# A change to a kernel

A Trainium2 kernel in Tile. Each change is traced through the code before it is run; then its result is given, and at the end why.

## The inputs

From the reference program:

~~~python
D_MODEL = 1024
BATCH = 1
SEQ = 256
DEPTH = 1
D_MIX = D_MODEL
ATT_HEADS = 8
ATT_KV_HEADS = 2
ATT_HEAD_DIM = D_MIX // 16
ATT_WIDTH = ATT_HEADS * ATT_HEAD_DIM
ATT_KV_WIDTH = ATT_KV_HEADS * ATT_HEAD_DIM
WINDOW = 128
MLSTM_HEADS = 4
MLSTM_WIDTH = D_MIX - ATT_WIDTH
MLSTM_HEAD_DIM = MLSTM_WIDTH // MLSTM_HEADS
MLSTM_CHUNK = 64
QK_CONV_WIDTH = 4
IN_COLS = ATT_WIDTH + 2 * ATT_KV_WIDTH + 4 * MLSTM_WIDTH + 2 * MLSTM_HEADS
X_HEADS = 4
X_HEAD_DIM = D_MODEL // X_HEADS
MEM_LEN = 256
D_FF = 2816
FFN_CONV_WIDTH = 3
RMS_EPS = 1e-6
NEG_BIG = -1e30
DEPTH_2 = 2
CHUNK = 64
N_A = max(1, DEPTH_2 // 2)
N_B = DEPTH_2 - N_A
GDN_HEADS = 8
GDN_HEAD_DIM = 128
GDN_WIDTH = GDN_HEADS * GDN_HEAD_DIM
CONV_WIDTH = 4
SB_HEADS = 16
SB_HEAD_DIM = 64
SB_WIDTH = SB_HEADS * SB_HEAD_DIM
Q_BLOCK = 128
EPS = 1e-6
_drawn_inputs = setup_inputs
def setup_inputs(seed=0):
    out = dict(first_inputs(seed))
    for name, value in second_inputs(seed + 1).items():
        if name != "x":
            out[name + "_2"] = value
    return out
def setup_inputs(seed=0):
    import zlib
    import numpy as np
    out = dict(_drawn_inputs(seed))
    spreads = {}
    factors = {'norm_mix_g': 6.434,
     'conv_qk_b': 8.0,
     'attn_sinks': 4.001,
     'norm_xattn_g': 8.0,
     'norm_mem_g': 8.0,
     'norm_ffn_g': 3.789,
     'conv_ffn_b': 5.439,
     'norm_final_g': 2.83,
     'norm_g_2': 8.0,
     'b_ada_2': 2.899,
     'a_log_a_2': 3.215,
     'o_gain_a_2': 8.0,
     'kv_norm_g_2': 8.0,
     'b_ada_kv_2': 8.0,
     'k_gain_2': 8.0,
     'q_gain_b_2': 8.0}
    for name, (base, spread) in spreads.items():
        noise = np.random.default_rng([zlib.crc32(name.encode()), seed]).standard_normal(out[name].shape)
        drawn = base * np.exp(spread * noise) if base else spread * noise
        out[name] = jnp.asarray(drawn.astype(out[name].dtype))
    for name, factor in factors.items():
        out[name] = (out[name] * factor).astype(out[name].dtype)
    return out
~~~

## The kernel

This version passes the check below. Parts that the changes do not touch are left out, as marked.

~~~python
import math
from contextlib import ExitStack
import numpy as np
import concourse.bass as bass
import concourse.tile as tile
from concourse import mybir
from concourse._compat import with_exitstack
F32 = mybir.dt.float32
F32R = mybir.dt.float32r
BF16 = mybir.dt.bfloat16
AF = mybir.ActivationFunctionType
ALU = mybir.AluOpType
AX = mybir.AxisListType
PSUM = bass.MemoryType.PSUM
P = 128
T = 256
D = 1024
KT = 8
# ... lines 19 to 28 left out
def _layout(inp):
# ... lines 30 to 35 left out
    w_main = np.concatenate([w_in[:, :512][:, perm], w_in[:, 512:2816]], axis=1)
    a["w_in"] = _chunks(w_main)
    a["wg_m"] = np.ascontiguousarray(w_in[:, 2816:2824].reshape(KT, P, 8).transpose(1, 0, 2))
    w_out = i["w_out"][0]
    a["w_out"] = _chunks(np.concatenate([w_out[:512][perm], w_out[512:]], axis=0))
    a["wq"] = _chunks(i["wq_x"][0])
    a["wkv"] = _chunks(i["wkv_x"][0])
    a["wo"] = _chunks(i["wo_x"][0])
    up = i["w_up"][0]
    up = np.stack([up[:, :DFF].reshape(D, 22, P), up[:, DFF:].reshape(D, 22, P)], axis=2)
    a["w_up"] = _chunks(np.ascontiguousarray(up.reshape(D, 2 * DFF)))
    a["w_down"] = np.ascontiguousarray(
# ... lines 48 to 54 stand in the diff
    a["w_in_a"] = _chunks(np.ascontiguousarray(w_a[:, :4096]))
    a["wg_a"] = np.ascontiguousarray(w_a[:, 4096:].reshape(KT, P, 16).transpose(1, 0, 2))
    a["w_out_a"] = _chunks(i["w_out_a_2"][0])
    a["w_kv"] = _chunks(i["w_kv_2"])
    a["w_in_b"] = _chunks(i["w_in_b_2"][0])
    a["w_out_b"] = _chunks(i["w_out_b_2"][0])
    vec = []
    pos = 0
    def put(name, arr):
        nonlocal pos
        vec.append(np.asarray(arr, np.float32))
# ... lines 66 to 91 left out
    put("a_log", np.tile(i["a_log_a_2"][0][None], (P, 1)))
# ... lines 93 to 102 left out
    def tput(name, arr):
        nonlocal pos2
        tab.append(np.asarray(arr, np.float32).reshape(P, -1))
        n = tab[-1].shape[1]
        _VEC[name] = (pos2, pos2 + n)
        pos2 += n
    tput("ident", np.eye(P))
    tput("ones", np.ones((P, P)))
    tput("bones", (r // 64 == c // 64))
    own = np.where(r >= c, r - c, 1e32)
    prev = np.where(c > r, r + P - c, 1e32)
    tput("dist", np.concatenate([own, prev, own], axis=1))
    tput("le", np.concatenate([(r <= c), np.ones((P, P))], axis=1))
    tput("gt", (r > c))
    tput("nge", -1.0 * (r >= c))
    tput("nones", -np.ones((P, P)))
# ... lines 119 to 126 stand in the diff
    tput("ohc", ohc)
    tput("mgt", np.where(r > c, NEG, 0.0))
    tput("mge", np.where(r >= c, NEG, 0.0))
    a["tab"] = np.ascontiguousarray(np.concatenate(tab, axis=1))
    return a
@with_exitstack
def body(ctx: ExitStack, tc: tile.TileContext, a, out, dbg=None):
    nc = tc.nc
    cp = ctx.enter_context(tc.tile_pool(name="cp", bufs=1))
    wp = ctx.enter_context(tc.tile_pool(name="wp", bufs=3))
    bp = ctx.enter_context(tc.tile_pool(name="bp", bufs=11))
    sp = ctx.enter_context(tc.tile_pool(name="sp", bufs=3))
    pm = ctx.enter_context(tc.tile_pool(name="pm", bufs=3, space=PSUM))
    pq = ctx.enter_context(tc.tile_pool(name="pq", bufs=5, space=PSUM))
    uid = [0]
    def nm(s):
        uid[0] += 1
        return f"{s}{uid[0]}"
    def big(dt=F32, shape=(P, KT, T)):
        return bp.tile(list(shape), dt, tag="big", name=nm("big"))
    def psm():
# ... lines 148 to 160 stand in the diff
    vec = cp.tile(list(a["vec"].shape), F32, name="vec")
    tab = cp.tile(list(a["tab"].shape), F32, name="tab")
    xT = big()
    memT = big()
# ... lines 165 to 171 stand in the diff
    def vr(name):
        s, e = _VEC[name]
        return vec[:, s:e]
    def tb(name, j=0, n=P):
        s = _VEC[name][0]
        return tab[:, s + j * n:s + (j + 1) * n]
    ident = tb("ident")
    ones = tb("ones")
    onec = ones[:, 0:1]
    mk16 = cp.tile([P, 3, P], BF16, name="mk16")
# ... lines 182 to 190 stand in the diff
        for s in (slice(0, h), slice(h, kt)):
            m = s.stop - s.start
            hi = wp.tile([P, m, n], F32R, tag="whi", name=nm("whi"), bufs=4)
            lo = wp.tile([P, m, n], F32R, tag="wlo", name=nm("wlo"), bufs=4)
            S.activation(hi, raw[:, s, :], AF.Copy)
            V.tensor_tensor(lo, raw[:, s, :], hi.bitcast(F32), op=ALU.subtract)
            out += [(hi[:, k, :], lo[:, k, :]) for k in range(m)]
        return out
    def split(src, hi, lo):
        S.activation(hi, src, AF.Copy)
        V.tensor_tensor(lo, src, hi.bitcast(F32), op=ALU.subtract)
    def proj(src, hh, n=2):
        wt = weights(src, KT, n * P)
        ps = psm()
        for k in range(KT):
            whi, wlo = wt[k]
            for m in range(n):
                ms = slice(m * P, (m + 1) * P)
                mm(ps[:, m, :], lhsT=whi[:, ms], rhs=hh[0][:, k, :],
                   start=(k == 0 and m == 0), stop=False, skip_group_check=True)
                mm(ps[:, m, :], lhsT=whi[:, ms], rhs=hh[1][:, k, :],
                   start=False, stop=False, skip_group_check=True)
                mm(ps[:, m, :], lhsT=wlo[:, ms], rhs=hh[0][:, k, :],
                   start=False, stop=(k == KT - 1), skip_group_check=True)
        return ps
    def proj_tok(src, hh):
        wt = weights(src, KT, T)
        ps = psm()
        for k in range(KT):
            whi, wlo = wt[k]
            for t in range(2):
                q = slice(t * P, (t + 1) * P)
                mm(ps[:, t, :], lhsT=hh[0][:, k, q], rhs=whi,
                   start=(k == 0 and t == 0), stop=False, skip_group_check=True)
                mm(ps[:, t, :], lhsT=hh[0][:, k, q], rhs=wlo,
                   start=False, stop=False, skip_group_check=True)
                mm(ps[:, t, :], lhsT=hh[1][:, k, q], rhs=whi,
                   start=False, stop=(k == KT - 1), skip_group_check=True)
        return ps
    def rstd(ss, n, shape=(P, T), tag=None, bufs=1):
        w = int(np.prod(shape[1:]))
        own = None if w in GEN else "rstd%d" % w
# ... lines 233 to 250 stand in the diff
        for k in range(KT):
            t = sm((P, T))
            V.tensor_scalar(t, x[:, k, :], vc(g, k), None, op0=ALU.mult)
            split(t, hi[:, k, :], lo[:, k, :])
        return hi, lo
    def bc2(ap):
# ... lines 257 to 291 stand in the diff
        ps = proj(a["wkv"][c], hm)
        V.tensor_tensor(kxT[:, 2 * c:2 * c + 2, :], ps, bc2(rm), op=ALU.mult)
    ssx = sumsq(xT)
    rx = rstd(ssx, D, tag="rs", bufs=2)
    hx = (big(F32R), big(F32R))
    for k in range(KT):
        t = sm((P, T))
        V.scalar_tensor_tensor(t, xT[:, k, :], vc("g_mix", k), rx, op0=ALU.mult, op1=ALU.mult)
        split(t, hx[0][:, k, :], hx[1][:, k, :])
    m1 = big()
    aqT, akT = m1[:, 0:4, :], m1[:, 4, :]
    av = m1[:, 5, :].rearrange("p (t n) -> p t n", t=2)
    mqk = big()
    m2 = big()
    mv = m2[:, 0:4, :].rearrange("p (t c) n -> p t (c n)", t=2)
    sg = m2[:, 4:8, :]
    for c in range(2):
        ps = proj(a["w_in"][c], hx)
        S.activation(aqT[:, 2 * c:2 * c + 2, :], ps, AF.Copy)
    wt = weights(a["w_in"][2], KT, T)
    ps = psm()
    pv = psq((P, 2, P))
    for k in range(KT):
        whi, wlo = wt[k]
        for i, (w, h) in enumerate(((whi, 0), (whi, 1), (wlo, 0))):
            mm(ps[:, 0, :], lhsT=w[:, 0:P], rhs=hx[h][:, k, :],
               start=(k == 0 and i == 0), stop=(k == KT - 1 and i == 2))
        for t in range(2):
            for i, (w, h) in enumerate(((whi, 0), (wlo, 0), (whi, 1))):
                mm(pv[:, t, :], lhsT=hx[h][:, k, t * P:(t + 1) * P], rhs=w[:, P:2 * P],
                   start=(k == 0 and i == 0 and t == 0), stop=(k == KT - 1 and i == 2),
                   skip_group_check=True)
    S.activation(akT, ps[:, 0, :], AF.Copy)
    S.activation(av, pv, AF.Copy)
    gw = cp.tile([P, KT, 8], F32, name="gw")
    nc.scalar.dma_start(out=gw, in_=a["wg_m"])
# ... lines 328 to 335 stand in the diff
            S.activation(y, ps, AF.Identity, scale=vc(names + str(taps - 1), j), bias=vc(bias, j))
        for s in range(1, taps):
            V.scalar_tensor_tensor(y[:, s:], ps[:, :T - s], vc(names + str(taps - 1 - s), j),
                                   y[:, s:], op0=ALU.mult, op1=ALU.add)
        return y
    for c in range(4):
# ... lines 342 to 354 stand in the diff
            for i, (w, h) in enumerate(((gwh, 0), (gwh, 1), (gwl, 0))):
                mm(pif[:, g, :], lhsT=w[:, k, g * 4:g * 4 + 4], rhs=hx[h][:, k, :],
                   start=(k == 0 and i == 0), stop=(k == KT - 1 and i == 2))
    rows_ = big()
    gi, gf, ge, gB, gG, gm = (rows_[0:4, i, :] for i in range(6))
    gA, gn, rd = gi, gf, ge
    one4 = ones[0:4, 0:1].to_broadcast([4, T])
# ... lines 362 to 375 stand in the diff
        PE.transpose(pac[:, t, :], gA[:, t * P:(t + 1) * P], ident[0:4, 0:4])
    acol = sm((P, 2, 4), "acol")
    V.tensor_copy(acol, pac)
    cat = (big(F32R), big(F32R))
    mx = sm((P, 8, 2), "mx")
    nmx = sm((P, 8, 2), "nmx")
    es = sm((P, 8, 2), "es")
    den = sm((P, 8, 2), "den")
    tscs = [big(F32, (P, 4, 384)) for _ in range(2)]
    tsc = [tscs[h // 4][:, h % 4, :] for h in range(8)]
    for h in range(8):
        j, b = h % 4, (h // 4) * 64
        bs = slice(b, b + 64)
        pss = psq((P, 384))
        mm(pss[:, 0:P], lhsT=aqT[bs, j, 0:P], rhs=akT[bs, 0:P], start=True, stop=True)
        mm(pss[:, P:384], lhsT=aqT[bs, j, P:T], rhs=akT[bs, :], start=True, stop=True)
        V.scalar_tensor_tensor(tsc[h], tb("dist", 0, 384), -8.0 * 2.0 ** -(h + 1), pss,
                               op0=ALU.mult, op1=ALU.add)
        V.tensor_reduce(mx[:, h, 0:1], tsc[h][:, 0:P], axis=AX.X, op=ALU.max)
        V.tensor_reduce(mx[:, h, 1:2], tsc[h][:, P:384], axis=AX.X, op=ALU.max)
    sk = vr("sinks").unsqueeze(2).to_broadcast([P, 8, 2])
# ... lines 397 to 406 stand in the diff
    pos = {}
    for h in [0, 4, 1, 5, 2, 6, 3, 7]:
        j, b = h % 4, (h // 4) * 64
        bs = slice(b, b + 64)
        for n, q in ((0, slice(0, P)), (1, slice(P, 384))):
            V.tensor_scalar(tsc[h][:, q], tsc[h][:, q], den[:, h, n:n + 1], None, op0=ALU.mult)
        pt = psq((P, 384))
        for q in range(3):
            PE.transpose(pt[:, q * P:(q + 1) * P], tsc[h][:, q * P:(q + 1) * P], ident)
        pT = sm((P, 384))
        S.activation(pT, pt, AF.Copy)
        if b == 0:
            pos[j] = psq((P, T))
        po = pos[j]
        mm(po[bs, :], lhsT=av[:, 0, bs], rhs=pT[:, 0:T], start=True, stop=False)
        mm(po[bs, P:T], lhsT=av[:, 1, bs], rhs=pT[:, T:384], start=False, stop=True)
        if b:
            split(po, cat[0][:, j, :], cat[1][:, j, :])
    def onehot(h):
        o = sm((16, P), "oh", bufs=3)
        G.tensor_copy(o, ident[0:16, h:h + 1].to_broadcast([16, P]))
        return o
    pd = psq((4, T))
    for h in range(4):
        pe = psq((P, 384))
        oh = onehot(h)[0:4]
        mm(pe[:, 0:T], lhsT=oh, rhs=gn, start=True, stop=False, skip_group_check=True)
        mm(pe[:, T:384], lhsT=oh, rhs=gn[:, P:T], start=False, stop=False, skip_group_check=True)
# ... lines 435 to 442 stand in the diff
        s2 = sm((P, 384))
        V.scalar_tensor_tensor(s2, pss, 128.0 ** -0.5, W, op0=ALU.mult, op1=ALU.mult)
        pn = psq((P, T))
        hs = slice(h * P, (h + 1) * P)
        mm(pn, lhsT=mv[:, 0, hs], rhs=s2[:, 0:T], start=True, stop=False)
        mm(pn[:, P:T], lhsT=mv[:, 1, hs], rhs=s2[:, T:384], start=False, stop=True)
        oc = tb("ohc", h, 4)
        mm(pd, lhsT=oc, rhs=s2[:, 0:T], start=(h == 0), stop=False)
        mm(pd[:, P:T], lhsT=oc, rhs=s2[:, T:384], start=False, stop=(h == 3))
        V.tensor_tensor(sg[:, h, :], pn, sg[:, h, :], op=ALU.mult)
    S.activation(rd, pd, AF.Abs)
    V.tensor_tensor(rd, rd, gm, op=ALU.max)
    V.reciprocal(rd, rd)
    for h in range(4):
        pb = psq((P, T))
        mm(pb, lhsT=onehot(h)[0:4], rhs=rd, start=True, stop=True)
        t2 = sm((P, T))
        V.tensor_tensor(t2, sg[:, h, :], pb, op=ALU.mult)
        split(t2, cat[0][:, 4 + h, :], cat[1][:, 4 + h, :])
    for c in range(4):
        ps = proj_tok(a["wkv"][4 + c], hm)
        for t in range(2):
            V.tensor_scalar(vx[:, t, c * T:(c + 1) * T], ps[:, t, :], rmc[:, t:t + 1], None, op0=ALU.mult)
    def residual(src, hh, x):
        xn = big()
        for c in range(4):
            ps = proj(src[c], hh)
            V.tensor_tensor(xn[:, 2 * c:2 * c + 2, :], ps, x[:, 2 * c:2 * c + 2, :], op=ALU.add)
# ... lines 471 to 476 stand in the diff
    for c in range(4):
        ps = proj(a["wq"][c], hq)
        V.tensor_tensor(qxT[:, 2 * c:2 * c + 2, :], ps, bc2(rq), op=ALU.mult)
    cat2 = (big(F32R), big(F32R))
    for h in range(4):
        PT = sm((P, 2, T))
        for n in range(2):
            q = slice(n * P, (n + 1) * P)
            pss = psq((P, T))
            for d in range(2):
                mm(pss, lhsT=qxT[:, 2 * h + d, q], rhs=kxT[:, 2 * h + d, :], start=(d == 0), stop=(d == 1))
            m1 = sm((P, 3), "xm", bufs=3)
# ... lines 489 to 495 stand in the diff
            for m in range(2):
                PE.transpose(pt[:, m, :], p[:, m * P:(m + 1) * P], ident)
            S.activation(PT[:, :, q], pt, AF.Copy)
        for d in range(2):
            po = psq((P, T))
            cs = slice(h * 256 + d * P, h * 256 + (d + 1) * P)
            for m in range(2):
                mm(po, lhsT=vx[:, m, cs], rhs=PT[:, m, :], start=(m == 0), stop=(m == 1))
# ... lines 504 to 509 stand in the diff
    ul = [big(F32R) for _ in range(3)]
    for m in range(22):
        ps = proj(a["w_up"][m], hf)
# ... lines 513 to 519 stand in the diff
    x3 = big()
    for m in range(8):
        ps = psm()
        n = 0
        for hf_ in range(2):
            wt = weights(a["w_down"][2 * m + hf_], 11, P)
            for k in range(11):
                whi, wlo = wt[k]
                kk = hf_ * 11 + k
                for w, u in ((whi, uh), (whi, ul), (wlo, uh)):
                    mm(ps[:, 0, :], lhsT=w, rhs=u[kk // 8][:, kk % 8, :], start=(n == 0), stop=(n == 65))
# ... lines 531 to 541 stand in the diff
        V.scalar_tensor_tensor(y0[:, k, :], x3[:, k, :], vc("g_fin", k), r3, op0=ALU.mult, op1=ALU.mult)
    dump("x1", y0)
    def modulated(x, r, mg, sh):
        hi, lo = big(F32R), big(F32R)
        for k in range(KT):
            t = sm((P, T))
            V.scalar_tensor_tensor(t, x[:, k, :], mg[:, k:k + 1], r, op0=ALU.mult, op1=ALU.mult)
            V.tensor_scalar(t, t, sh[:, k:k + 1], None, op0=ALU.add)
            split(t, hi[:, k, :], lo[:, k, :])
        return hi, lo
    ry = rstd(sumsq(y0), D, tag="rs", bufs=2)
    ha = modulated(y0, ry, mg0, sh0)
    gwa = cp.tile([P, KT, 16], F32, name="gwa")
    nc.scalar.dma_start(out=gwa, in_=a["wg_a"])
    gwah = cp.tile([P, KT, 16], F32R, name="gwah")
    gwal = cp.tile([P, KT, 16], F32R, name="gwal")
    split(gwa, gwah, gwal)
    pg = psq((P, 2, 16))
    for t in range(2):
        for k in range(KT):
            for i, (w, h) in enumerate(((gwah, 0), (gwal, 0), (gwah, 1))):
                mm(pg[:, t, :], lhsT=ha[h][:, k, t * P:(t + 1) * P], rhs=w[:, k, :],
                   start=(k == 0 and i == 0), stop=(k == KT - 1 and i == 2))
# ... lines 565 to 602 stand in the diff
    V.tensor_tensor(rows[:, :, 8:16], rn[:, :, 8:16], beta, op=ALU.mult)
    prow = psq((16, 2, P))
    for t in range(2):
        PE.transpose(prow[:, t, :], rows[:, t, :], ident)
    rowT = sm((16, T), "rowT")
    V.tensor_copy(rowT, prow)
    AT_ = [big(F32, (P, 4, 384)) for _ in range(2)]
# ... lines 610 to 633 stand in the diff
        pe = psq((P, 384))
        mm(pe[:, 0:T], lhsT=gt, rhs=g0[:, 0:T], start=True, stop=False, skip_group_check=True)
        mm(pe[:, P:T], lhsT=ones, rhs=g0[:, T:384], start=False, stop=False, skip_group_check=True)
        mm(pe[:, T:384], lhsT=gt, rhs=g0[:, T:384], start=False, stop=False, skip_group_check=True)
# ... lines 638 to 699 stand in the diff
        Y1 = Ys[(2 * h + 1) // GB][:, (2 * h + 1) % GB, :]
        pv = psq((P, 3, P))
        vn = sm((P, 3, P))
        mm(pv[:, 0, :], lhsT=Y0, rhs=bV[:, 0, h, :], start=True, stop=True)
        S.activation(vn[:, 0, :], pv[:, 0, :], AF.Copy)
        mm(pv[:, 1, :], lhsT=U[h][:, P:T], rhs=vn[:, 0, :], start=True, stop=True)
        V.tensor_tensor(vn[:, 1, :], bV[:, 1, h, :], pv[:, 1, :], op=ALU.subtract)
        mm(pv[:, 2, :], lhsT=Y1, rhs=vn[:, 1, :], start=True, stop=True)
        S.activation(vn[:, 2, :], pv[:, 2, :], AF.Copy)
        po = psq((P, T))
        mm(po, lhsT=vn[:, 0, :], rhs=AT[h][:, 0:T], start=True, stop=False)
        mm(po[:, P:T], lhsT=vn[:, 2, :], rhs=AT[h][:, T:384], start=False, stop=True)
        sq = sm((P, T))
        S.activation(sq, po, AF.Square)
        pr = psq((P, T))
        mm(pr, lhsT=ones, rhs=sq, start=True, stop=True)
        r = rstd(pr, 128.0)
        t1 = sm((P, T))
        V.scalar_tensor_tensor(t1, po, vc("o_gain"), r, op0=ALU.mult, op1=ALU.mult)
        V.tensor_tensor(t1, t1, zs[:, h, :], op=ALU.mult)
        split(t1, cat3[0][:, h, :], cat3[1][:, h, :])
    y1 = big()
    for c in range(4):
        ps = proj(a["w_out_a"][c], cat3)
        for m in range(2):
            k = 2 * c + m
# ... lines 726 to 747 stand in the diff
        for c in range(4):
            ps = proj(src[c], hh)
            sq = sm((P, 2, T))
            S.activation(sq, ps, AF.Square)
            pr = psq((P, 2, T))
            mm(pr, lhsT=bones, rhs=sq, start=True, stop=True)
            r = rstd(pr, 64.0, (P, 2, T))
            V.scalar_tensor_tensor(o[:, 2 * c:2 * c + 2, :], ps, vc(gain), r, op0=ALU.mult, op1=ALU.mult)
            if scale is not None:
                V.tensor_scalar(o[:, 2 * c:2 * c + 2, :], o[:, 2 * c:2 * c + 2, :], scale, None, op0=ALU.mult)
        return o
    kb_ = headnorm([a["w_kv"][c] for c in range(4)], hk, "k_gain", None)
    qb_ = headnorm([a["w_in_b"][c] for c in range(4)], hb, "q_gain", 0.125)
    vb = big(F32, (P, 2, D))
# ... lines 762 to 797 stand in the diff
        for m in range(2):
            k = 2 * c + m
            V.scalar_tensor_tensor(o[:, m, :], ps[:, m, :], gt1[:, k:k + 1], y1[:, k, :],
                                   op0=ALU.mult, op1=ALU.add)
        nc.sync.dma_start(out=out[:, 2 * c:2 * c + 2, :], in_=o)
def kernel(**inputs):
# ... lines 804 to 815 left out
~~~

## The check

Each version is built for the chip and then run in the instruction-level simulator with its race detector on. The run must end, and the outputs must be finite and agree with the reference within bounds. A version can fail by a data race, a semaphore race, a deadlock, NaN or inf, wrong values, a read of memory that it has not written, or a refusal by the build. The simulator fills memory that was never written with NaN and refuses most reads of bytes that still belong to an earlier tile. Tile gives a tile its slot at its first write; tiles of one tag take their slots in the order in which the code first writes them, while other ready work may be reordered; a deadlock over slots is found when the kernel is built.

## Change 1, to the kernel above

~~~diff
--- before.py
+++ after.py
@@ -48,7 +48,7 @@
         i["w_down"][0].reshape(2, 11, P, 8, P).transpose(3, 0, 2, 1, 4).reshape(16, P, 11, P))
     def ada(w):
         n = w.shape[1] // D
-        return w.reshape(4, 2, P, n, D).transpose(3, 0, 2, 1, 4)
+        return w.reshape(KT, P, n, D).transpose(2, 0, 1, 3)
     a["w_ada"] = np.ascontiguousarray(np.concatenate(
         [ada(i["w_ada_2"][0]), ada(i["w_ada_kv_2"]), ada(i["w_ada_2"][1])], axis=0))
     w_a = i["w_in_a_2"][0]
@@ -119,8 +119,10 @@
     lv = []
     for l in range(7):
         b = 1 << l
-        lv.append(((r // (2 * b)) == (c // (2 * b))) & ((r % (2 * b)) < b) & ((c % (2 * b)) >= b))
-    tput("lev", np.concatenate(lv, axis=1))
+        m = ((r // (2 * b)) == (c // (2 * b))) & ((r % (2 * b)) < b) & ((c % (2 * b)) >= b)
+        lv.append(m if l == 0 else m.T)
+    tput("lev0", lv[0])
+    tput("levT", np.concatenate(lv[1:], axis=1))
     ohc = np.zeros((P, 4, 4))
     for h in range(4):
         ohc[:, h, h] = 1.0
@@ -148,13 +150,30 @@
         return pm.tile([P, 2, T], F32, tag="pm", name=nm("pm"))
     def psq(shape=(P, 512)):
         return pq.tile(list(shape), F32, tag="pq", name=nm("pq"))
-    GEN = {256: ("s1", 9), 384: ("s15", 7), 512: ("s2", 5)}
+    GEN = {256: ("s1", 8), 384: ("s15", 6), 512: ("s2", 5)}
     def sm(shape, tag=None, dt=F32, bufs=1):
         if tag is None:
             tag, bufs = GEN[int(np.prod(shape[1:]))]
         return sp.tile(list(shape), dt, tag=tag, name=nm(tag), bufs=bufs)
     V, S, G, PE = nc.vector, nc.scalar, nc.gpsimd, nc.tensor
     mm = PE.matmul
+    SETS = {AF.Exp: "natural_log_exp_and_others", AF.Ln: "natural_log_exp_and_others",
+            AF.Silu: "silu_and_others", AF.Sigmoid: "sigmoid_and_others"}
+    phase = {"set": None, "load": None, "ops": []}
+    NOSYNC = mybir.DependencyInfo(mybir.DependencyClass.NoSync, mybir.DependencyReason.DATA)
+    def act(out, in_, func, **kw):
+        want = SETS.get(func)
+        if want is None:
+            return S.activation(out, in_, func, **kw)
+        if phase["set"] != want:
+            ld = S.preload_act_table_set(want)
+            for p in phase["ops"] or ([phase["load"]] if phase["load"] else []):
+                tc.add_manual_dep(ld.ins, p.ins.name, NOSYNC, reason="table order")
+            phase.update(set=want, load=ld, ops=[])
+        i = S.activation(out, in_, func, **kw)
+        tc.add_manual_dep(i.ins, phase["load"].ins.name, NOSYNC, reason="table order")
+        phase["ops"].append(i)
+        return i
     def dump(name, ap):
         if dbg is not None and name in dbg:
             nc.sync.dma_start(out=dbg[name], in_=ap)
@@ -165,7 +184,7 @@
     nc.sync.dma_start(out=memT, in_=a["memT"])
     nc.scalar.dma_start(out=vec, in_=a["vec"])
     nc.scalar.dma_start(out=tab, in_=a["tab"])
-    nc.sync.dma_start(out=xT, in_=a["xT"])
+    nc.scalar.dma_start(out=xT, in_=a["xT"])
     def vc(name, j=0):
         s = _VEC[name][0]
         return vec[:, s + j:s + j + 1]
@@ -182,9 +201,13 @@
     V.tensor_copy(mk16[:, 0, :], ident)
     V.tensor_copy(mk16[:, 1, :], tb("mgt"))
     V.tensor_copy(mk16[:, 2, :], tb("mge"))
+    tri = cp.tile([P, 2, P], F32R, name="tri")
+    V.tensor_copy(tri[:, 0, :], tb("nge"))
+    V.tensor_copy(tri[:, 1, :], tb("nones"))
+    nge, nones = tri[:, 0, :], tri[:, 1, :]
     id16, mgt16, mge16 = mk16[:, 0, :], mk16[:, 1, :], mk16[:, 2, :]
     def weights(src, kt, n):
-        raw = wp.tile([P, kt, n], F32, tag="raw", name=nm("raw"), bufs=4)
+        raw = wp.tile([P, kt, n], F32, tag="raw", name=nm("raw"), bufs=3)
         nc.sync.dma_start(out=raw, in_=src)
         h = (kt + 1) // 2
         out = []
@@ -233,18 +256,25 @@
         v, y, t = (sm(shape, own and own + x) for x in "vyt")
         r = sm(shape, tag, bufs=bufs) if tag else v
         V.tensor_scalar(v, ss, 1.0 / n, EPS, op0=ALU.mult, op1=ALU.add)
-        S.activation(y, v, AF.Ln)
-        S.activation(y, y, AF.Exp, scale=-0.5)
+        act(y, v, AF.Ln)
+        act(y, y, AF.Exp, scale=-0.5)
         V.tensor_tensor(t, y, y, op=ALU.mult)
         V.scalar_tensor_tensor(t, t, -0.5, v, op0=ALU.mult, op1=ALU.mult)
         V.scalar_tensor_tensor(r, t, 1.5, y, op0=ALU.add, op1=ALU.mult)
         return r
-    def sumsq(x, sq=None):
+    def sumsq(x):
         ss = psq((P, T))
-        for k in range(KT):
-            s = sm((P, T)) if sq is None else sq[:, k, :]
+        acc = sm((P, T), "ssacc", bufs=2)
+        G.tensor_tensor(acc, x[:, 0, :], x[:, 0, :], op=ALU.mult)
+        for k in range(1, KT - 2):
+            s = sm((P, T))
+            G.tensor_tensor(s, x[:, k, :], x[:, k, :], op=ALU.mult)
+            G.tensor_tensor(acc, acc, s, op=ALU.add)
+        mm(ss, lhsT=ones, rhs=acc, start=True, stop=False)
+        for k in (KT - 2, KT - 1):
+            s = sm((P, T))
             S.activation(s, x[:, k, :], AF.Square)
-            mm(ss, lhsT=ones, rhs=s, start=(k == 0), stop=(k == KT - 1))
+            mm(ss, lhsT=ones, rhs=s, start=False, stop=(k == KT - 1))
         return ss
     def gained(x, g):
         hi, lo = big(F32R), big(F32R)
@@ -257,35 +287,39 @@
         return ap.unsqueeze(1).to_broadcast([P, 2, T])
     def ada_gemv(i, bias):
         acc = sm((P, D), "acc")
-        for kk in range(4):
-            raw = wp.tile([P, 2, D], F32, tag="raw", name=nm("raw"), bufs=4)
-            nc.sync.dma_start(out=raw, in_=a["w_ada"][i, kk])
-            for q in range(2):
-                k = kk * 2 + q
-                if k == 0:
-                    V.tensor_scalar(acc, raw[:, q, :], cact[:, 0:1], None, op0=ALU.mult)
-                else:
-                    V.scalar_tensor_tensor(acc, raw[:, q, :], cact[:, k:k + 1], acc,
-                                           op0=ALU.mult, op1=ALU.add)
-        ps = psq((P, 8))
-        for j in range(8):
-            mm(ps[:, j:j + 1], lhsT=acc[:, j * P:(j + 1) * P], rhs=onec,
-               start=(j == 0), stop=True, skip_group_check=True)
+        for k in range(KT):
+            raw = acc if k == 0 else wp.tile([P, D], F32, tag="araw", name=nm("araw"), bufs=2)
+            nc.sync.dma_start(out=raw, in_=a["w_ada"][i, k])
+            G.tensor_tensor(raw, raw, cact[:, k:k + 1].to_broadcast([P, D]), op=ALU.mult)
+            if k:
+                G.tensor_tensor(acc, acc, raw, op=ALU.add)
         o = cp.tile([P, 8], F32, name=nm("mod"))
-        V.tensor_tensor(o, ps, bias, op=ALU.add)
+        for q in range(2):
+            pt = psq((P, 4, P))
+            for j in range(4):
+                PE.transpose(pt[:, j, :], acc[:, (4 * q + j) * P:(4 * q + j + 1) * P], ident)
+            V.tensor_reduce(o[:, 4 * q:4 * q + 4], pt, axis=AX.X, op=ALU.add)
+        V.tensor_tensor(o, o, bias, op=ALU.add)
         return o
     cact = cp.tile([P, 8], F32, name="cact")
-    S.activation(cact, vr("c"), AF.Silu)
-    sqm = big()
-    ssm = sumsq(memT, sqm)
+    act(cact, vr("c"), AF.Silu)
+    hm = gained(memT, "g_mem")
+    ssm = psq((P, T))
+    sa = sm((P, T), "ssacc", bufs=2)
+    for k in range(KT):
+        if k == 0:
+            S.activation(sa, memT[:, 0, :], AF.Square)
+        else:
+            t = sm((P, T))
+            S.activation(t, memT[:, k, :], AF.Square)
+            V.tensor_tensor(sa, sa, t, op=ALU.add)
+    mm(ssm, lhsT=ones, rhs=sa, start=True, stop=True)
     rm = rstd(ssm, D, tag="rs", bufs=2)
     pc = psq((P, 2))
     for t in range(2):
-        for k in range(KT):
-            mm(pc[:, t:t + 1], lhsT=sqm[:, k, t * P:(t + 1) * P], rhs=onec,
-               start=(k == 0), stop=(k == KT - 1))
+        mm(pc[:, t:t + 1], lhsT=sa[:, t * P:(t + 1) * P], rhs=onec, start=(t == 0), stop=True,
+           skip_group_check=True)
     rmc = rstd(pc, D, (P, 2), tag="rmc")
-    hm = gained(memT, "g_mem")
     kxT = big()
     vx = big(F32, (P, 2, D))
     for c in range(4):
@@ -328,8 +362,8 @@
     gwh = cp.tile([P, KT, 8], F32R, name="gwh")
     gwl = cp.tile([P, KT, 8], F32R, name="gwl")
     split(gw, gwh, gwl)
-    def conv(ps, taps, names, j, bias=None):
-        y = sm((P, T))
+    def conv(ps, taps, names, j, bias=None, out=None):
+        y = sm((P, T)) if out is None else out
         if bias is None:
             S.activation(y, ps, AF.Identity, scale=vc(names + str(taps - 1), j))
         else:
@@ -342,13 +376,13 @@
         ps = proj(a["w_in"][3 + c], hx)
         for m in range(2):
             y = conv(ps[:, m, :], 4, "cqk", 2 * c + m, "cqkb")
-            S.activation(mqk[:, 2 * c + m, :], y, AF.Silu)
+            act(mqk[:, 2 * c + m, :], y, AF.Silu)
     for c in range(2):
         ps = proj_tok(a["w_in"][7 + c], hx)
         S.activation(mv[:, :, c * T:(c + 1) * T], ps, AF.Copy)
     for c in range(2):
         ps = proj(a["w_in"][9 + c], hx)
-        S.activation(sg[:, 2 * c:2 * c + 2, :], ps, AF.Sigmoid)
+        act(sg[:, 2 * c:2 * c + 2, :], ps, AF.Sigmoid)
     pif = psq((4, 2, T))
     for g in range(2):
         for k in range(KT):
@@ -362,14 +396,14 @@
     V.tensor_scalar(gi, pif[:, 0, :], vc("b_g", 0)[0:4], None, op0=ALU.add)
     V.tensor_scalar(gf, pif[:, 1, :], vc("b_g", 1)[0:4], None, op0=ALU.add)
     S.activation(ge, gf, AF.Abs)
-    S.activation(ge, ge, AF.Exp, scale=-1.0)
-    S.activation(ge, ge, AF.Ln, bias=1.0)
+    act(ge, ge, AF.Exp, scale=-1.0)
+    act(ge, ge, AF.Ln, bias=1.0)
     V.scalar_tensor_tensor(ge, gf, 0.0, ge, op0=ALU.min, op1=ALU.subtract)
     V.tensor_tensor_scan(gB, one4, ge, 0.0, op0=ALU.mult, op1=ALU.add)
     V.tensor_tensor(gA, gi, gB, op=ALU.subtract)
     V.tensor_tensor_scan(gG, gA, gA, 0.0, op0=ALU.max, op1=ALU.max)
     V.tensor_tensor(gm, gB, gG, op=ALU.add)
-    S.activation(gm, gm, AF.Exp, scale=-1.0)
+    act(gm, gm, AF.Exp, scale=-1.0)
     V.tensor_scalar(gn, gG, -1.0, None, op0=ALU.mult)
     pac = psq((P, 2, 4))
     for t in range(2):
@@ -397,10 +431,10 @@
     V.scalar_tensor_tensor(nmx, mx, 0.125, sk, op0=ALU.mult, op1=ALU.max)
     V.tensor_tensor(es, sk, nmx, op=ALU.subtract)
     V.tensor_scalar(nmx, nmx, -1.0, None, op0=ALU.mult)
-    S.activation(es, es, AF.Exp)
+    act(es, es, AF.Exp)
     for h in range(8):
         for n, q in ((0, slice(0, P)), (1, slice(P, 384))):
-            S.activation(tsc[h][:, q], tsc[h][:, q], AF.Exp, scale=0.125,
+            act(tsc[h][:, q], tsc[h][:, q], AF.Exp, scale=0.125,
                          bias=nmx[:, h, n:n + 1], accum_out=den[:, h, n:n + 1])
     V.tensor_tensor(den, den, es, op=ALU.add)
     V.reciprocal(den, den)
@@ -435,8 +469,8 @@
         mm(pe[:, 0:P], lhsT=id16, rhs=mgt16, start=False, stop=False, skip_group_check=True)
         mm(pe[:, T:384], lhsT=id16, rhs=mgt16, start=False, stop=True, skip_group_check=True)
         W = sm((P, 384))
-        S.activation(W[:, 0:T], pe[:, 0:T], AF.Exp, bias=acol[:, 0, h:h + 1])
-        S.activation(W[:, T:384], pe[:, T:384], AF.Exp, bias=acol[:, 1, h:h + 1])
+        act(W[:, 0:T], pe[:, 0:T], AF.Exp, bias=acol[:, 0, h:h + 1])
+        act(W[:, T:384], pe[:, T:384], AF.Exp, bias=acol[:, 1, h:h + 1])
         pss = psq((P, 384))
         mm(pss[:, 0:T], lhsT=mqk[:, 4 + h, 0:P], rhs=mqk[:, h, :], start=True, stop=True)
         mm(pss[:, T:384], lhsT=mqk[:, 4 + h, P:T], rhs=mqk[:, h, P:T], start=True, stop=True)
@@ -471,6 +505,11 @@
         return xn
     x1 = residual(a["w_out"], cat, xT)
     dump("x_mix", x1)
+    sh0 = ada_gemv(0, vr("b_ada0")[:, 0:8])
+    sc0 = ada_gemv(1, vr("b_ada0")[:, 8:16])
+    gt0 = ada_gemv(2, vr("b_ada0")[:, 16:24])
+    mg0 = cp.tile([P, 8], F32, name="mg0")
+    V.scalar_tensor_tensor(mg0, sc0, 1.0, vr("g_a"), op0=ALU.add, op1=ALU.mult)
     hq = gained(x1, "g_x")
     rq = rstd(sumsq(x1), D, tag="rs", bufs=2)
     qxT = big()
@@ -489,7 +528,7 @@
             V.tensor_reduce(m1[:, 0:1], pss, axis=AX.X, op=ALU.max)
             V.tensor_scalar(m1[:, 0:1], m1[:, 0:1], -0.0625, None, op0=ALU.mult)
             p = sm((P, T))
-            S.activation(p, pss, AF.Exp, scale=0.0625, bias=m1[:, 0:1], accum_out=m1[:, 1:2])
+            act(p, pss, AF.Exp, scale=0.0625, bias=m1[:, 0:1], accum_out=m1[:, 1:2])
             V.reciprocal(m1[:, 2:3], m1[:, 1:2])
             V.tensor_scalar(p, p, m1[:, 2:3], None, op0=ALU.mult)
             pt = psq((P, 2, P))
@@ -504,6 +543,15 @@
             split(po, cat2[0][:, 2 * h + d, :], cat2[1][:, 2 * h + d, :])
     x2 = residual(a["wo"], cat2, x1)
     dump("x_xattn", x2)
+    shk = ada_gemv(3, vr("b_adakv")[:, 0:8])
+    sck = ada_gemv(4, vr("b_adakv")[:, 8:16])
+    sh1 = ada_gemv(5, vr("b_ada1")[:, 0:8])
+    sc1 = ada_gemv(6, vr("b_ada1")[:, 8:16])
+    gt1 = ada_gemv(7, vr("b_ada1")[:, 16:24])
+    mgk = cp.tile([P, 8], F32, name="mgk")
+    V.scalar_tensor_tensor(mgk, sck, 1.0, vr("g_kv"), op0=ALU.add, op1=ALU.mult)
+    mg1 = cp.tile([P, 8], F32, name="mg1")
+    V.scalar_tensor_tensor(mg1, sc1, 1.0, vr("g_b"), op0=ALU.add, op1=ALU.mult)
     hf = gained(x2, "g_ffn")
     rf = rstd(sumsq(x2), D, tag="rs", bufs=2)
     uh = [big(F32R) for _ in range(3)]
@@ -513,7 +561,7 @@
         p = sm((P, 2, T))
         V.tensor_tensor(p, ps, bc2(rf), op=ALU.mult)
         y = conv(p[:, 0, :], 3, "cff", m, "cffb")
-        S.activation(y, y, AF.Silu)
+        act(y, y, AF.Silu)
         t = sm((P, T))
         G.tensor_tensor(t, y, p[:, 1, :], op=ALU.mult)
         split(t, uh[m // 8][:, m % 8, :], ul[m // 8][:, m % 8, :])
@@ -531,11 +579,6 @@
                     n += 1
         V.tensor_tensor(x3[:, m, :], ps[:, 0, :], x2[:, m, :], op=ALU.add)
     dump("x_ffn", x3)
-    sh0 = ada_gemv(0, vr("b_ada0")[:, 0:8])
-    sc0 = ada_gemv(1, vr("b_ada0")[:, 8:16])
-    gt0 = ada_gemv(2, vr("b_ada0")[:, 16:24])
-    mg0 = cp.tile([P, 8], F32, name="mg0")
-    V.scalar_tensor_tensor(mg0, sc0, 1.0, vr("g_a"), op0=ALU.add, op1=ALU.mult)
     r3 = rstd(sumsq(x3), D, tag="rs", bufs=2)
     y0 = big()
     for k in range(KT):
@@ -565,38 +608,38 @@
     def gc(tag, n=8):
         return sm((P, 2, n), tag)
     beta, ga, gx_, gdec = gc("beta"), gc("ga"), gc("gx_"), gc("gdec")
-    S.activation(beta, pg[:, :, 0:8], AF.Exp, scale=-1.0)
+    act(beta, pg[:, :, 0:8], AF.Exp, scale=-1.0)
     V.tensor_scalar(beta, beta, 1.0, None, op0=ALU.add)
     V.reciprocal(beta, beta)
     dtb = vr("dt_b").unsqueeze(1).to_broadcast([P, 2, 8])
     V.tensor_tensor(ga, pg[:, :, 8:16], dtb, op=ALU.add)
     S.activation(gx_, ga, AF.Abs)
-    S.activation(gx_, gx_, AF.Exp, scale=-1.0)
-    S.activation(gx_, gx_, AF.Ln, bias=1.0)
+    act(gx_, gx_, AF.Exp, scale=-1.0)
+    act(gx_, gx_, AF.Ln, bias=1.0)
     V.scalar_tensor_tensor(ga, ga, 0.0, gx_, op0=ALU.max, op1=ALU.add)
     ea = sm((P, 8), "ea")
-    S.activation(ea, vr("a_log"), AF.Exp)
+    act(ea, vr("a_log"), AF.Exp)
     V.scalar_tensor_tensor(gdec, ga, -1.0, ea.unsqueeze(1).to_broadcast([P, 2, 8]),
                            op0=ALU.mult, op1=ALU.mult)
     qkv = [big(), big(), big()]
     pn = psq((P, 2, 16))
-    for c in range(12):
+    def qkv_chunk(c):
         ps = proj(a["w_in_a"][c], ha)
         for m in range(2):
             j = 2 * c + m
-            y = conv(ps[:, m, :], 4, "ca", j)
             d = qkv[j // 8][:, j % 8, :]
-            S.activation(d, y, AF.Silu)
+            conv(ps[:, m, :], 4, "ca", j, out=d)
             if j < 16:
+                act(d, d, AF.Silu)
                 sq = sm((P, T))
                 G.tensor_tensor(sq, d, d, op=ALU.mult)
                 for t in range(2):
                     mm(pn[:, t, j:j + 1], lhsT=sq[:, t * P:(t + 1) * P], rhs=onec,
-                       start=(t == 0 and j == 0), stop=True, skip_group_check=True)
-    zs = big()
-    for c in range(4):
-        ps = proj(a["w_in_a"][12 + c], ha)
-        S.activation(zs[:, 2 * c:2 * c + 2, :], ps, AF.Silu)
+                       start=(t == 0 and first[0]), stop=True, skip_group_check=True)
+                    first[0] = False
+    first = [True]
+    for c in (4, 5, 6, 7, 0, 1, 2, 3):
+        qkv_chunk(c)
     rn = rstd(pn, 1.0, (P, 2, 16), tag="rn")
     rows = gc("rows", 16)
     V.tensor_scalar(rows[:, :, 0:8], rn[:, :, 0:8], 128.0 ** -0.5, None, op0=ALU.mult)
@@ -610,24 +653,10 @@
     U_ = [big(F32, (P, 4, 384)) for _ in range(2)]
     AT = [AT_[h // 4][:, h % 4, :] for h in range(8)]
     U = [U_[h // 4][:, h % 4, :] for h in range(8)]
-    bV = big(F32, (P, 2, 8, P))
     le = tb("le", 0, 256)
     gt = tb("gt")
     for h in range(8):
-        qT, kT, vT = (qkv[i][:, h, :] for i in range(3))
-        pt = psq((P, 2, P))
-        for t in range(2):
-            PE.transpose(pt[:, t, :], vT[:, t * P:(t + 1) * P], ident)
-        for t in range(2):
-            S.activation(bV[:, t, h, :], pt[:, t, :], AF.Copy, scale=beta[:, t, h:h + 1])
-        kb = sm((P, T))
-        pb = psq((P, T))
-        mm(pb, lhsT=onehot(h), rhs=rowT, start=True, stop=True)
-        qn = sm((P, T))
-        V.tensor_tensor(qn, qT, pb, op=ALU.mult)
-        pb = psq((P, T))
-        mm(pb, lhsT=onehot(8 + h), rhs=rowT, start=True, stop=True)
-        V.tensor_tensor(kb, kT, pb, op=ALU.mult)
+        qT, kT = (qkv[i][:, h, :] for i in range(2))
         g0 = sm((P, 384))
         G.tensor_tensor(g0[:, 0:T], le, gdec[:, 0, h:h + 1].to_broadcast([P, T]), op=ALU.mult)
         G.tensor_tensor(g0[:, T:384], le[:, 0:P], gdec[:, 1, h:h + 1].to_broadcast([P, P]), op=ALU.mult)
@@ -638,62 +667,82 @@
         mm(pe[:, 0:P], lhsT=id16, rhs=mgt16, start=False, stop=False, skip_group_check=True)
         mm(pe[:, T:384], lhsT=id16, rhs=mgt16, start=False, stop=True, skip_group_check=True)
         dec = sm((P, 384))
-        S.activation(dec, pe, AF.Exp)
-        for src, dst in ((kb, U), (qn, AT)):
+        act(dec, pe, AF.Exp)
+        for dst, src, r0 in ((U, kT, 8), (AT, qT, 0)):
+            pb = psq((P, T))
+            mm(pb, lhsT=onehot(r0 + h), rhs=rowT, start=True, stop=True)
+            n = sm((P, T))
+            V.tensor_tensor(n, src, pb, op=ALU.mult)
             ps = psq((P, 384))
-            mm(ps[:, 0:T], lhsT=kT[:, 0:P], rhs=src, start=True, stop=True)
-            mm(ps[:, T:384], lhsT=kT[:, P:T], rhs=src[:, P:T], start=True, stop=True)
+            mm(ps[:, 0:T], lhsT=kT[:, 0:P], rhs=n, start=True, stop=True)
+            mm(ps[:, T:384], lhsT=kT[:, P:T], rhs=n[:, P:T], start=True, stop=True)
             V.scalar_tensor_tensor(dst[h][:, 0:T], ps[:, 0:T], rn[:, 0, 8 + h:9 + h], dec[:, 0:T],
                                    op0=ALU.mult, op1=ALU.mult)
             V.scalar_tensor_tensor(dst[h][:, T:384], ps[:, T:384], rn[:, 1, 8 + h:9 + h], dec[:, T:384],
                                    op0=ALU.mult, op1=ALU.mult)
+    for c in range(8, 12):
+        qkv_chunk(c)
+    act(qkv[2], qkv[2], AF.Silu)
+    bV = big(F32, (P, 2, 8, P))
+    for h in range(8):
+        pt = psq((P, 2, P))
+        for t in range(2):
+            PE.transpose(pt[:, t, :], qkv[2][:, h, t * P:(t + 1) * P], ident)
+        for t in range(2):
+            V.tensor_scalar(bV[:, t, h, :], pt[:, t, :], beta[:, t, h:h + 1], None, op0=ALU.mult)
     NG, GB = 4, 4
-    lev = [tb("lev", l) for l in range(7)]
-    blk = [(h, t) for h in range(8) for t in range(2)]
     X_, Y_ = big(F32, (P, NG, GB, P)), big(F32, (P, NG, GB, P))
     Xs = [X_[:, g] for g in range(NG)]
     Ys = [Y_[:, g] for g in range(NG)]
+    blk = [(h, t) for h in range(8) for t in range(2)]
     def ublk(i):
         h, t = blk[i]
         return U[h][:, 0:P] if t == 0 else U[h][:, T:384]
     for g in range(NG):
         for q in range(GB):
-            t = sm((P, P), "y1", bufs=2)
-            G.tensor_tensor(t, ublk(g * GB + q), lev[0], op=ALU.mult)
+            t = sm((P, P), "y1", bufs=1)
+            G.tensor_tensor(t, ublk(g * GB + q), tb("lev0"), op=ALU.mult)
             G.tensor_tensor(Ys[g][:, q, :], ident, t, op=ALU.subtract)
         px = psq((P, GB, P))
         for q in range(GB):
             PE.transpose(px[:, q, :], Ys[g][:, q, :], ident)
         S.activation(Xs[g], px, AF.Copy)
-    T2_ = [big(F32, (P, 4, GB, P)) for _ in range(3)]
-    for t in T2_:
-        G.memset(t, 0.0)
-    T2 = {(l, i): T2_[(l - 1) // 2][:, (l - 1) % 2 * 2 + i] for l in range(1, 7) for i in range(2)}
+    zs = big()
+    zc = [0]
+    def z_chunk():
+        c = zc[0]
+        if c < 4:
+            ps = proj(a["w_in_a"][12 + c], ha)
+            S.activation(zs[:, 2 * c:2 * c + 2, :], ps, AF.Copy)
+            zc[0] += 1
     for l in range(1, 7):
         b = 1 << l
+        mk = tb("levT", l - 1).unsqueeze(1).to_broadcast([P, GB, P])
+        t2s, pys, pxs = {}, {}, {}
         for g in range(NG):
-            W = sm((P, GB, P))
+            pt = psq((P, GB, P))
             for q in range(GB):
-                G.tensor_tensor(W[:, q, :], ublk(g * GB + q), lev[l], op=ALU.mult)
-            def fh(ap, half):
-                return ap.rearrange("p (n two b) -> p n two b", two=2, b=b)[:, :, half, :]
-            pt = psq((P, GB, 64))
+                mm(pt[:, q, :], lhsT=ublk(g * GB + q), rhs=Xs[g][:, q, :], start=True, stop=True)
+            t2s[g] = sm((P, GB, P))
+            V.tensor_tensor(t2s[g], pt, mk, op=ALU.mult)
+        for g in range(NG):
+            if l < 6:
+                px = psq((P, GB, P))
+                for q in range(GB):
+                    mm(px[:, q, :], lhsT=Ys[g][:, q, :], rhs=t2s[g][:, q, :], start=True, stop=True)
+                xv, pv = (v.rearrange("p g (n two b) -> p (g n) two b", two=2, b=b)[:, :, 0, :]
+                          for v in (Xs[g], px))
+            py = psq((P, GB, P))
             for q in range(GB):
-                mm(pt[:, q, :], lhsT=W[:, q, :], rhs=fh(Xs[g][:, q, :], 0), start=True, stop=True)
-            t2 = T2[l, g % 2]
-            S.activation(t2.rearrange("p g (n two b) -> p (g n) two b", two=2, b=b)[:, :, 0, :],
-                         pt.rearrange("p g (n b) -> p (g n) b", b=b), AF.Copy)
-            py = psq((P, GB, 64))
-            for q in range(GB):
-                mm(py[:, q, :], lhsT=t2[:, q, :], rhs=fh(Ys[g][:, q, :], 1), start=True, stop=True)
+                mm(py[:, q, :], lhsT=t2s[g][:, q, :], rhs=Ys[g][:, q, :], start=True, stop=True)
             if l < 6:
-                px = psq((P, GB, 64))
-                for q in range(GB):
-                    mm(px[:, q, :], lhsT=Ys[g][:, q, :], rhs=fh(t2[:, q, :], 0), start=True, stop=True)
-                xv = Xs[g].rearrange("p g (n two b) -> p (g n) two b", two=2, b=b)[:, :, 0, :]
-                V.tensor_tensor(xv, xv, px.rearrange("p g (n b) -> p (g n) b", b=b), op=ALU.subtract)
-            yv = Ys[g].rearrange("p g (n two b) -> p (g n) two b", two=2, b=b)[:, :, 1, :]
-            V.tensor_tensor(yv, yv, py.rearrange("p g (n b) -> p (g n) b", b=b), op=ALU.subtract)
+                V.tensor_tensor(xv, xv, pv, op=ALU.subtract)
+            yv, pv = (v.rearrange("p g (n two b) -> p (g n) two b", two=2, b=b)[:, :, 1, :]
+                      for v in (Ys[g], py))
+            V.tensor_tensor(yv, yv, pv, op=ALU.subtract)
+    for _ in range(4):
+        z_chunk()
+    act(zs, zs, AF.Silu)
     cat3 = (big(F32R), big(F32R))
     for h in range(8):
         Y0 = Ys[(2 * h) // GB][:, (2 * h) % GB, :]
@@ -726,22 +775,13 @@
             V.scalar_tensor_tensor(y1[:, k, :], ps[:, m, :], gt0[:, k:k + 1], y0[:, k, :],
                                    op0=ALU.mult, op1=ALU.add)
     dump("x_gdn", y1)
-    shk = ada_gemv(3, vr("b_adakv")[:, 0:8])
-    sck = ada_gemv(4, vr("b_adakv")[:, 8:16])
-    sh1 = ada_gemv(5, vr("b_ada1")[:, 0:8])
-    sc1 = ada_gemv(6, vr("b_ada1")[:, 8:16])
-    gt1 = ada_gemv(7, vr("b_ada1")[:, 16:24])
-    mgk = cp.tile([P, 8], F32, name="mgk")
-    V.scalar_tensor_tensor(mgk, sck, 1.0, vr("g_kv"), op0=ALU.add, op1=ALU.mult)
-    mg1 = cp.tile([P, 8], F32, name="mg1")
-    V.scalar_tensor_tensor(mg1, sc1, 1.0, vr("g_b"), op0=ALU.add, op1=ALU.mult)
     r1 = rstd(sumsq(y1), D, tag="rs", bufs=2)
     hk = modulated(y1, r1, mgk, shk)
     hb = modulated(y1, r1, mg1, sh1)
     zb = big()
     for c in range(4):
         ps = proj(a["w_in_b"][4 + c], hb)
-        S.activation(zb[:, 2 * c:2 * c + 2, :], ps, AF.Silu)
+        act(zb[:, 2 * c:2 * c + 2, :], ps, AF.Silu)
     bones = tb("bones")
     def headnorm(src, hh, gain, scale):
         o = big()
@@ -762,36 +802,48 @@
     for c in range(4):
         ps = proj_tok(a["w_kv"][4 + c], hk)
         S.activation(vb[:, :, c * T:(c + 1) * T], ps, AF.Copy)
-    nge, nones = tb("nge"), tb("nones")
     cat4 = (big(F32R), big(F32R))
-    for h in range(16):
-        j, b = h // 2, (h % 2) * 64
-        bs = slice(b, b + 64)
-        pl = psq((P, 384))
-        mm(pl[:, 0:T], lhsT=kb_[bs, j, 0:P], rhs=qb_[bs, j, :], start=True, stop=False, skip_group_check=True)
-        mm(pl[:, T:384], lhsT=kb_[bs, j, P:T], rhs=qb_[bs, j, P:T], start=False, stop=False, skip_group_check=True)
-        mm(pl[:, 0:P], lhsT=id16, rhs=mge16, start=False, stop=False, skip_group_check=True)
-        mm(pl[:, T:384], lhsT=id16, rhs=mge16, start=False, stop=True, skip_group_check=True)
-        e = sm((P, 384))
-        S.activation(e, pl, AF.Abs)
-        S.activation(e, e, AF.Exp, scale=-1.0)
-        S.activation(e, e, AF.Ln, bias=1.0)
-        spl = sm((P, 384))
-        V.scalar_tensor_tensor(spl, pl, 0.0, e, op0=ALU.max, op1=ALU.add)
-        mm(pl[:, 0:T], lhsT=nge, rhs=spl[:, 0:T], start=False, stop=False, skip_group_check=True)
-        mm(pl[:, P:T], lhsT=nones, rhs=spl[:, T:384], start=False, stop=False, skip_group_check=True)
-        mm(pl[:, T:384], lhsT=nge, rhs=spl[:, T:384], start=False, stop=True, skip_group_check=True)
-        w = sm((P, 384))
-        S.activation(w, pl, AF.Exp)
-        if b == 0:
-            po = psq((P, T))
-        vs = slice(h * 64, (h + 1) * 64)
-        mm(po[bs, :], lhsT=vb[:, 0, vs], rhs=w[:, 0:T], start=True, stop=False)
-        mm(po[bs, P:T], lhsT=vb[:, 1, vs], rhs=w[:, T:384], start=False, stop=True)
-        if b:
-            t1 = sm((P, T))
-            V.tensor_tensor(t1, po, zb[:, j, :], op=ALU.mult)
-            split(t1, cat4[0][:, j, :], cat4[1][:, j, :])
+    for j in range(8):
+        pa = psq((P, 2, T))
+        pb = psq((P, 2, P))
+        for i in range(2):
+            bs = slice(i * 64, i * 64 + 64)
+            mm(pa[:, i, :], lhsT=kb_[bs, j, 0:P], rhs=qb_[bs, j, :], start=(i == 0), stop=False, skip_group_check=True)
+            mm(pb[:, i, :], lhsT=kb_[bs, j, P:T], rhs=qb_[bs, j, P:T], start=(i == 0), stop=False, skip_group_check=True)
+        mk = mge16.unsqueeze(1).to_broadcast([P, 2, P])
+        mm(pa[:, :, 0:P], lhsT=id16, rhs=mk, start=False, stop=False, skip_group_check=True)
+        mm(pb, lhsT=id16, rhs=mk, start=False, stop=False, skip_group_check=True)
+        em = big(F32, (P, 2, 768))
+        e, m = em[:, 0, :], em[:, 1, :]
+        V.tensor_scalar(m[:, 0:512], pa, 0.0, None, op0=ALU.max)
+        V.tensor_scalar(m[:, 512:768], pb, 0.0, None, op0=ALU.max)
+        V.scalar_tensor_tensor(e[:, 0:512], m[:, 0:512], -2.0, pa, op0=ALU.mult, op1=ALU.add)
+        V.scalar_tensor_tensor(e[:, 512:768], m[:, 512:768], -2.0, pb, op0=ALU.mult, op1=ALU.add)
+        act(e, e, AF.Exp)
+        act(e, e, AF.Ln, bias=1.0)
+        G.tensor_tensor(m, m, e, op=ALU.add)
+        sp2 = big(F32R, (P, 2, 768))
+        shi, slo = sp2[:, 0, :], sp2[:, 1, :]
+        S.activation(shi, m, AF.Copy)
+        V.tensor_tensor(slo, m, shi.bitcast(F32), op=ALU.subtract)
+        for last, x in ((False, shi), (True, slo)):
+            xa = x[:, 0:512].rearrange("p (i t) -> p i t", i=2)
+            xb = x[:, 512:768].rearrange("p (i t) -> p i t", i=2)
+            mm(pa, lhsT=nge, rhs=xa, start=False, stop=False, skip_group_check=True)
+            mm(pa[:, :, P:T], lhsT=nones, rhs=xb, start=False, stop=last, skip_group_check=True)
+            mm(pb, lhsT=nge, rhs=xb, start=False, stop=last, skip_group_check=True)
+        w = e
+        act(w[:, 0:512], pa, AF.Exp)
+        act(w[:, 512:768], pb, AF.Exp)
+        po = psm()[:, 0, :]
+        for i in range(2):
+            bs = slice(i * 64, i * 64 + 64)
+            vs = slice((2 * j + i) * 64, (2 * j + i + 1) * 64)
+            mm(po[bs, :], lhsT=vb[:, 0, vs], rhs=w[:, i * T:(i + 1) * T], start=True, stop=False)
+            mm(po[bs, P:T], lhsT=vb[:, 1, vs], rhs=w[:, 512 + i * P:512 + (i + 1) * P], start=False, stop=True)
+        t1 = sm((P, T))
+        V.tensor_tensor(t1, po, zb[:, j, :], op=ALU.mult)
+        split(t1, cat4[0][:, j, :], cat4[1][:, j, :])
     for c in range(4):
         ps = proj(a["w_out_b"][c], cat4)
         o = sm((P, 2, T))
~~~

### Trace

1. The diff, in order.
- `ada`, `w_ada`: layout becomes (n, 8, 128, 1024).
- `lev` splits into `lev0` and transposed `levT`, the same 7×128 columns.
- GEN: s1 9→8, s15 7→6. `act` adds table loads with NoSync edges.
- `xT` load moves to the scalar queue. New F32R `tri`; `raw` 4→3 slots.
- `rstd` uses `act`. `sumsq` sums k=0..5 on GpSimd into `ssacc`.
- `ada_gemv`: GpSimd, `araw` ×2, four-block PE transposes, reduce.
- `memT` statistics use `sa`; `hm` is earlier; `sqm` is gone.
- `conv(out=)`; activations become `act`; gemvs move earlier.
- GDN: k chunks, q chunks, per-head scores, then v chunks, `bV`, a new inversion, `zs`.
- Last attention: head pairs in `pa`, `pb`, `em`, `sp2`, with `po` from `psm`.

2. Space. `raw` loses 8192 B; `araw` adds 2×4096. `ssacc` adds 2048 and `tri` 1024; s1 loses 1024, s15 1536, `y1` 512. The sum is 0 B. `em` and `sp2` take 2·768·4 = 6144 B, inside the 8192 B big slot.

3. Is `ada_gemv` still the same product? `w_ada[i,k]` is rows k·128+p, matching `cact[:, k]`. At k=0 `raw` is `acc`, loaded by DMA and scaled; k=1..7 add. For q=1, j=3, block 7 is transposed to [column, p] and `tensor_reduce` over p gives `o[:, 7]`. One `pt` is 4·128·4 = 2048 B, one bank. The indices 0..7 match 3+2+3 slabs. `acc` has one slot; the next gemv waits for the transposes.

4. `sumsq`: k=0 starts `acc`, k=1..5 are added, k=6 and 7 are squared on ScalarE. The matmuls are start, middle, stop at k=7. For `memT`, `sa` sums all eight. `pc` column 0 has start=True and clears the bits of the bank; column 1 with start=False finds a clear bit and overwrites, as the Trainium skill's PSUM page states.

5. Can the table edges make a cycle? `add_manual_dep(ld.ins, p.ins.name, ...)` and `add_manual_dep(i.ins, phase["load"].ins.name, ...)` both place the later instruction first and name the earlier one. Every edge follows code order: Silu(`cact`), Ln/Exp, Silu(`mqk`), Sigmoid(`sg`), Exp, and so on. Copy, Square, Identity and Abs stay outside. The ScalarE page says cheap functions appear in every set, naming copy, identity and abs.

6. Slots of `big` (11) in the first attention: xT, hm×2, kxT, m1, mqk, m2, rows_, tscs×2 make 10, so `cat[1]` would be the twelfth. The unchanged heads settle it: heads 1..3 can run on with pos[0..3] plus one `pt` in 5 pq slots, after which m1 and tscs are released. The exponentials of `tsc` precede this loop and share one set, so no new edge blocks it.

7. GDN slots: y0, ha×2, k, q, U×2, AT×2 make 9, and qkv[2] makes 10. After the heads q and k go, leaving 8; bV makes 9, and Y_ and X_ make 11 at most. qkv[2] goes after its transposes, so `zs` fits at 11. ha then goes (9) and cat3 makes 11. `y1` comes after the head loop has released U, AT, bV, X and Y.

8. `qkv_chunk`: c=4 writes j=8, c=7 ends at j=15, c=0..3 give j=0..7. `first[0]` is true only at c=4, m=0, t=0, so one start clears `pn`; every other column is written once. `first` is bound before the first call. v chunks have j≥16, skip `pn`, and get one Silu over the finished `qkv[2]`.

9. Inversion. X is block-diagonal with blocks of b. Level l: `pt` = UᵀX, masked by `levT[l-1]` (row in the high half, column in the low half). For a low column, X selects only rows of that low block, so the product equals the masked-U product. At l=1, b=2; at l=3, b=8; at l=6, b=64 and `px` is skipped. `px` = Yᵀt2 changes low columns, `py` = t2ᵀY high columns, the halves subtracted. `pv` names `px` when X is updated, and only then is rebound to `py`. Both matmuls read Y before its subtraction. The mask leaves zeros elsewhere, so the removed memset is not missed. Four `t2s` live in s2's 5 slots; each group needs at most `px`, `py` and a rotating `pt` in 5 banks.

10. Last attention, written bits. `pa` i=0 starts its bank, i=1 goes to columns 256..511 with clear bits; `pb` likewise with 128-column halves. The masks, nge and nones then accumulate. Each head's 256 columns get nge·xa, and the second 128 get nones·xb. `pa` is 2048 B. `po[bs, :]` starts twice, in quadrants 0-1 and 2-3, which are separate zero regions.

11. Row tiles: do `kb_[0:64]` and `kb_[64:128]` collide in one bank? The PSUM page warns of different row tiles at once. Order is pa0, pb0, pa1, pb1. pb0 shares pa0's rows, so it streams behind pa0; the TensorE page says matmuls start in program order, so pa1 starts no earlier than pb0. In the same way pb1 is behind pa1. The printed order separates each pair, though the last drain of pa0 is not bounded exactly and a reordering of pb0 would expose it. This remains a risk.

12. Values: m = max(pa,0), e = pa−2m = −|pa|, so ln(1+exp(e))+m is softplus. A masked entry gives 0, and w = exp(huge negative) = 0. `shi`+`slo` keep nearly full precision, and −1 is exact in `tri`. `w = e` is overwritten only after the GpSimd add by tracked dependency.

13. Operand forms: `m[:, 0:512]` against `pa` of [128,2,256] differs in rank, equal in elements. `V.tensor_copy(rowT, prow)` has the same form, but for `tensor_scalar` and `scalar_tensor_tensor` no line settles it. Each such instruction has one PSUM input. No GpSimd operand is in PSUM.

14. Big slots there: y1, zb, kb_, qb_, vb, cat4×2 are 7, with 4 left for `em` and `sp2` once hk and hb are done.

15. Forecast: no step reached a certain failure. The riskiest new access is the second row tile into `pa`, covered by the intervening `pb` matmul; the rank mismatch and the table preload are smaller build risks. The version is expected to pass.

Verdict before the run: it passes the check (chance of passing: 75 in 100).

### Result

The version failed with a data race.

~~~text
PsumBankConflict: PSUM bank conflict (core 0): PE WRITE(pq1463_9299) and the earlier PE WRITE(pq1463_9299) both use PSUM bank 5, partitions 0-31, and nothing orders them: the earlier instruction is PE instruction #5662 and engine PE is only synchronized with PE instructions through #5565. PSUM collision: two Tensor Engine matmuls from different row tiles (stationary operands at SBUF partitions 0 and 64, tiling mode 64x128) write the same PSUM bank quadrant (partitions 0-127 and 0-127) without ordering. The PE array runs different row tiles of one tiling mode concurrently; on trn2 this is NRT error 1004 (PSUM_COLLISION) at 4 or more fp32 columns per matmul and silently wrong sums at 1-2 columns.
Prior Instruction I-9301 :  PE Matmult out=[dt.float32@pq1463_9299_set:[[512, 128], [1, 256]]] in=[dt.float32@big1391_8759_set:[[2048, 64], [1, 256]], dt.float32@big1346_8465_set:[[2048, 64], [1, 128]]] start_tensor_calc=True stop_tensor_calc=False tile_size=(64, 128) tile_position=(0, 0) 
Current Instruction I-9303 :  PE Matmult out=[dt.float32@pq1463_9299_set+256:[[512, 128], [1, 256]]] in=[dt.float32@big1391_8759_set+131072:[[2048, 64], [1, 256]], dt.float32@big1346_8465_set+131072:[[2048, 64], [1, 128]]] start_tensor_calc=False stop_tensor_calc=False tile_size=(64, 128) tile_position=(64, 0) 
~~~

## Why change 1 failed

Another version passed the same check. Against the failing version (the hunks that bear on the fault; one other is left out):

~~~diff
--- before.py
+++ after.py
@@ -803,13 +803,15 @@
         ps = proj_tok(a["w_kv"][4 + c], hk)
         S.activation(vb[:, :, c * T:(c + 1) * T], ps, AF.Copy)
     cat4 = (big(F32R), big(F32R))
-    for j in range(8):
+    for j, par in [(j, par) for j in range(0, 8, 2) for par in range(2)]:
+        bs = slice(par * 64, par * 64 + 64)
         pa = psq((P, 2, T))
         pb = psq((P, 2, P))
         for i in range(2):
-            bs = slice(i * 64, i * 64 + 64)
-            mm(pa[:, i, :], lhsT=kb_[bs, j, 0:P], rhs=qb_[bs, j, :], start=(i == 0), stop=False, skip_group_check=True)
-            mm(pb[:, i, :], lhsT=kb_[bs, j, P:T], rhs=qb_[bs, j, P:T], start=(i == 0), stop=False, skip_group_check=True)
+            mm(pa[:, i, :], lhsT=kb_[bs, j + i, 0:P], rhs=qb_[bs, j + i, :],
+               start=(i == 0), stop=False, skip_group_check=True)
+            mm(pb[:, i, :], lhsT=kb_[bs, j + i, P:T], rhs=qb_[bs, j + i, P:T],
+               start=(i == 0), stop=False, skip_group_check=True)
         mk = mge16.unsqueeze(1).to_broadcast([P, 2, P])
         mm(pa[:, :, 0:P], lhsT=id16, rhs=mk, start=False, stop=False, skip_group_check=True)
         mm(pb, lhsT=id16, rhs=mk, start=False, stop=False, skip_group_check=True)
~~~

The fault is in the score matmuls of the last attention. With `bs = slice(i * 64, i * 64 + 64)` inside `for i in range(2)`, `mm(pa[:, i, :], lhsT=kb_[bs, j, 0:P], ...)` contracts over partitions 0-63 for i=0 and 64-127 for i=1. These are row tiles (0, 0) and (64, 0) of the 64x128 mode, and both write the one bank of `pa`, over all 128 partitions. The message names this pair, I-9301 and I-9303, at column offsets 0 and 256. Disjoint columns do not help: the rule goes by bank and quadrant. `pb` repeats the pattern, a likely second pair. Only TensorE queue order stands between the two writes; the `pb` matmul between them gives no wait.

The deciding rule is in the message and in the Trainium skill's PSUM page: two row tiles may not write one bank at once, and software must synchronise them.

The printed hunk of the repair fixes `bs` per `par` and takes blocks `j + i`, so each bank receives 64-row matmuls from one row tile only. That is a cure. The other hunk is not printed.

A chip would be harmed: the page measured error 1004 at 4 or more columns, and these matmuls write 256.

The trace in hindsight. Step 11 named the right pair and then let it go: "The printed order separates each pair". It took program order of starts as separation. The TensorE page lets matmuls of different row tiles overlap, with starts about 4 ns apart, so one intervening `pb` matmul is no completion wait. The PSUM page asks for synchronisation, and the printed loop has none. Step 15 repeated the error as "covered by the intervening `pb` matmul". The replaced loop showed the contrast: each head took its own `pl = psq((P, 384))` and one `bs`, so no `pl` received two 64-row tiles.

Step 6 counts correctly: its list has ten tiles, so `cat[0]` is the eleventh and `cat[1]` the twelfth. Step 13 left the rank question open; the failing version has `m[:, 0:512]` against `pa`, and it was stopped by a race, not by a refusal of the build.

To carry over. When heads held on different partition halves are packed into one PSUM tile, list each matmul's start partition in SBUF beside its output bank. Two row tiles of one tiling mode in one bank and quadrant need a wait or an explicit drain between them, and neither disjoint columns nor a matmul issued between them supplies that order.
